# A change to a kernel

A Trainium2 kernel in raw Bass. Each change is traced through the code before it is run; then its result is given, and at the end why.

## The inputs

From the reference program:

~~~python
D_MODEL = 1024
BATCH = 1
SEQ = 512
DEPTH = 1
HEAD_DIM = 64
SSD_HEADS = 16
SSD_GROUPS = 2
SSD_STATE = 128
SSD_CONV = 4
SSD_CHUNK = 128
SSD_WIDTH = SSD_HEADS * HEAD_DIM
SSD_BC_WIDTH = SSD_GROUPS * SSD_STATE
SSD_XBC_WIDTH = SSD_WIDTH + 2 * SSD_BC_WIDTH
FOX_HEADS = 16
FOX_WIDTH = FOX_HEADS * HEAD_DIM
Q_BLOCK = 128
MIX_WIDTH = SSD_WIDTH + FOX_WIDTH
D_FF = 2816
FFN_CONV = 3
NORM_EPS = 1e-6
Z_END = SSD_WIDTH
XBC_END = Z_END + SSD_XBC_WIDTH
DT_END = XBC_END + SSD_HEADS
Q_END = DT_END + FOX_WIDTH
K_END = Q_END + FOX_WIDTH
V_END = K_END + FOX_WIDTH
IN_COLS = V_END + FOX_HEADS
PLE_DIM = 256
EPS = 1e-6
RET_HEADS = 4
RET_DK = 128
RET_DV = 128
RET_CHUNK = 128
SWA_HEADS = 8
SWA_KV_HEADS = 2
SWA_GROUP = SWA_HEADS // SWA_KV_HEADS
SWA_HD = 64
WINDOW = 128
N_GROUPS = 4
EXPERTS_PER_GROUP = 8
N_EXPERTS = N_GROUPS * EXPERTS_PER_GROUP
EXPERT_FF = 256
TOP_K = 2
RET_QK = RET_HEADS * RET_DK
RET_V = RET_HEADS * RET_DV
SWA_Q = SWA_HEADS * SWA_HD
def setup_inputs(seed=0):
    out = dict(first_inputs(seed))
    for name, value in second_inputs(seed + 1).items():
        if name != "x":
            out[name + "_2"] = value
    return out
def setup_inputs(seed=0):
    import zlib
    import numpy as np
    out = dict(_drawn_inputs(seed))
    spreads = {}
    factors = {'fox_q_norm_w': 6.348,
     'fox_k_norm_w': 5.681,
     'ffn_conv_b': 2.714,
     'mix_norm_g_2': 3.065,
     'ret_gn_g_2': 5.331,
     'ret_gn_b_2': 5.211,
     'q_norm_g_2': 8.0,
     'k_norm_g_2': 6.74,
     'attn_sinks_2': 115.165,
     'ffn_norm_g_2': 2.806,
     'b_router_group_2': 18.085,
     'b_router_expert_2': 6.475,
     'ple_gate_norm_g_2': 38.424,
     'ple_norm_g_2': 125.081}
    for name, (base, spread) in spreads.items():
        noise = np.random.default_rng([zlib.crc32(name.encode()), seed]).standard_normal(out[name].shape)
        drawn = base * np.exp(spread * noise) if base else spread * noise
        out[name] = jnp.asarray(drawn.astype(out[name].dtype))
    for name, factor in factors.items():
        out[name] = (out[name] * factor).astype(out[name].dtype)
    return out
~~~

## The kernel

This version passes the check below. Parts that the changes do not touch are left out, as marked.

~~~python
from contextlib import ExitStack
import numpy as np
import concourse.bass as bass
from concourse import mybir
F32 = mybir.dt.float32
F32R = mybir.dt.float32r
BF16 = mybir.dt.bfloat16
I32 = mybir.dt.int32
ALU = mybir.AluOpType
ACT = mybir.ActivationFunctionType
AX = mybir.AxisListType
P = 128
S = 512
T = S // P
D = 1024
DC = D // P
EPS = 1e-6
NEG = -1e30
HD = 64
H1 = 16
# ... lines 21 to 61 left out
class Chain:
    def __init__(self, eng, sem):
        self.eng, self.sem, self.n = eng, sem, 0
    def mark(self, ins):
        self.n += 1
        ins.then_inc(self.sem, 1)
        return self.n
    def wait(self, n=None):
        self.eng.wait_ge(self.sem, self.n if n is None else n)
    def link(self, ins):
        self.mark(ins)
        self.wait()
def bass_two_blocks(nc, x, cst_d, rows_d, mats_d, bias_d, ident_d, identb_d, maskT_d, maskL_d, sel_d, rb_d, tri_d,
                    pT_d, wstream, wexp, out):
    ctx = ExitStack()
    with ctx:
        def sem(name):
            return ctx.enter_context(nc.semaphore(name))
        base = 16512
        def at(name, shape, dt, off):
            return nc.alloc_sbuf_tensor_at(name, shape, dt, offset=base + int(off * 1024))
        ctx.enter_context(nc.sbuf_tensor("slab", [P, (229344 - 16512) // 4 - 32], F32))
        X = at("X", [P, T, D], F32, 0)
# ... lines 85 to 94 left out
        A = 67.25
# ... lines 96 to 105 left out
        rows = at("rows", [P, 7, S], F32, A + 92)
# ... lines 107 to 112 left out
        yt = at("yt", [P, 512], F32, A + 126)
        BR = at("BR", [P, S], F32R, A + 128)
        tok = at("tok", [P, 4, T, 32], F32, A + 130)
# ... lines 116 to 121 stand in the diff
        qT = at("qT", [P, DC, S], F32, A)
        kT = at("kT", [P, DC, S], F32, A + 16)
        MIXh1 = at("MIXh1", [P, DC, S], F32R, A + 64)
        MIXl1 = at("MIXl1", [P, DC, S], F32R, A + 80)
        Pb = at("Pb", [P, 2, 1280], F32, A + 112)
        PT = at("PT", [P, 1280], F32, A + 122)
# ... lines 128 to 130 left out
        fst = at("fst", [P, 3, 2, 4], F32, A + 131)
# ... lines 132 to 199 left out
        pTl = at("pTl", [P, 2, S], F32R, A + 112)
        ple = at("ple", [P, T, D], F32, A + 32)
        psq = at("psq", [P, 2 * T, 512], F32, A + 64)
# ... lines 203 to 208 stand in the diff
        def bset(s):
            return ps[:, 4 * s:4 * s + 4, :]
        x_loaded, misc_loaded = [sem(f"x_loaded{t}") for t in range(T)], sem("misc_loaded")
        raw_full = [sem(f"raw_full{i}") for i in range(RING)]
        hi_ready, lo_ready, unit_used = sem("hi_ready"), sem("lo_ready"), sem("unit_used")
        act_c, dve_c, pool_c = sem("act_c"), sem("dve_c"), sem("pool_c")
        n_ss, n_ms, n_rstd, n_xn, n_tr, n_hi, ht_lo = [sem(s) for s in "n_ss n_ms n_rstd n_xn n_tr n_hi ht_lo".split()]
        cvA, cvD, xbc_ready, z_done = [sem(s) for s in "cvA cvD xbc_ready z_done".split()]
        dtf_v, dtf_e, dtf_s, dtf_l, dtf_cs, br_hi, br_lo, dte_a, dte_d, tok_mm, tok_ready, ddg, dec_mm = [
            sem(s) for s in ("dtf_v dtf_e dtf_s dtf_l dtf_cs br_hi br_lo dte_a dte_d tok_mm tok_ready "
                             "ddg dec_mm").split()]
        xs_tr, xs_ready, cb_mm, cb_ready, xdw, st_mm, st_ready, bc_mm, ncum, dcy, sc_ready, yd_mm, yo_mm, y_done = [
            sem(s) for s in ("xs_tr xs_ready cb_mm cb_ready xdw st_mm st_ready bc_mm ncum dcy sc_ready yd_mm yo_mm "
                             "y_done").split()]
        mix_tr, mix_hi, mix_lo = [sem(s) for s in "mix_tr mix_hi mix_lo".split()]
        qkv_copied, qk_ss, qk_ln, qk_n, qk_tr = [
            sem(s) for s in "qkv_copied qk_ss qk_ln qk_n qk_tr".split()]
# ... lines 226 to 234 stand in the diff
                             "yr_hi yr_lo").split()]
        rvar, rpow, s_tr = [
            sem(s) for s in "rvar rpow s_tr".split()]
        sx_l = sem("sx_l")
        m_t, m_r, m_s, sbias_loaded = [
            sem(s) for s in "m_t m_r m_s sbias_loaded".split()]
        xg_f, xg_st, mb_ready, rk_mm, map_ready, map_mm, sidx_ready, eov_ready, x_tr, xt_h, xt_l, xe_zero = [
            sem(s) for s in ("xg_f xg_st mb_ready rk_mm map_ready map_mm sidx_ready eov_ready x_tr xt_h xt_l xe_zero"
                             ).split()]
        e_h, e_tr, e_hT, dn_mm, ye_a, ye_b, skip, xw_ready = [
            sem(s) for s in "e_h e_tr e_hT dn_mm ye_a ye_b skip xw_ready".split()]
        y_add = sem("y_add")
        xe_full = [sem(f"xe_full{i}") for i in range(2)]
        ye_st = [sem(f"ye_st{i}") for i in range(2)]
        dn_full = [sem(f"dn_full{i}") for i in range(2)]
# ... lines 250 to 256 stand in the diff
            c0 = COLS[name][0] + i
            return cst[:, c0:c0 + n]
        def col_at(name, i):
            return col(name, i) if isinstance(i, int) else cst[:, bass.ds(COLS[name][0] + i, 1)]
        def act_split(act, u, n=1):
            for i in range(u, u + n):
# ... lines 263 to 265 left out
                act.activation(hi[:, i % RING, :], raw[:, i % RING, :], ACT.Copy).then_inc(hi_ready, 1)
        def dve_split(dve, u, n=1):
            for i in range(u, u + n):
                dve.wait_ge(hi_ready, i + 1)
                dve.tensor_tensor(lo[:, i % RING, :], raw[:, i % RING, :], hi[:, i % RING, :].bitcast(F32),
                                  ALU.subtract).then_inc(lo_ready, 1)
# ... lines 272 to 295 left out
        def act_norm(act, n, xnb, wname):
            for t in range(T):
                if n == 0:
                    act.wait_ge(x_loaded[t], 16)
                else:
                    act.wait_ge(x_res, XRES(n, t))
                act.activation(xnb[:, t, :], X[:, t, :], ACT.Square, accum_out=small[:, t:t + 1]).then_inc(n_ss, 1)
            if n == 0:
                act.wait_ge(misc_loaded, 80)
            for c in range(DC):
                act.wait_ge(n_tr, DC * n + c + 1)
                act.activation(HTh[:, c, :], ps[:, c, :], ACT.Identity,
                               scale=col(wname, c)).then_inc(n_hi, 1)
# ... lines 309 to 311 left out
        def norm_scale(dve, n, t, xnb):
            dve.wait_ge(n_rstd, T * n + t + 1)
            dve.tensor_scalar(xnb[:, t, :], X[:, t, :], small[:, 8 + t:9 + t], None, ALU.mult).then_inc(n_xn, 1)
        def norm_rest(dve, n, wname):
            for c in range(DC):
                dve.wait_ge(n_hi, DC * n + c + 1)
                dve.scalar_tensor_tensor(HTl[:, c, :], ps[:, c, :], col(wname, c), HTh[:, c, :].bitcast(F32),
                                         ALU.mult, ALU.subtract).then_inc(ht_lo, 1)
# ... lines 320 to 341 left out
        FG = ((1, ((3, 0),)), (0, ((2, 0), (0, 384))), (2, ((1, 0),)))
        NG_ = len(FG)
        FOFF = (0, 128, 384, 768)
        PTB = ((3, 0), (4, 0), (5, 0), (4, 384))
# ... lines 346 to 348 left out
        def PE_B2(pe):
# ... lines 350 to 412 left out
            for g in range(SKV):
                pe.wait_ge(qT_done, DC + g + 1)
# ... lines 415 to 418 left out
            pe.wait_ge(qT_done, DC + 4)
            pe.wait_ge(kT_done, DC + SKV)
            def scores(h):
                r = slice(HD * (h % 2), HD * (h % 2) + HD)
                if h:
                    pe.wait_ge(sx_l, h)
                for i, (bank, o, n) in enumerate(SB):
                    mm = pe.matmul(ps[:, bank, o:o + n], sqT[r, h // 2, i * P:(i + 1) * P],
                                   skT[r, h // 4, (i + 1) * P - n:(i + 1) * P], start=True, stop=True)
                mm.then_inc(fx_qk, 1)
            def values(h):
                pe.wait_ge(fx_pA, H1 + h + 1)
                pe.wait_ge(fx_pD, H1 + h + 1)
# ... lines 432 to 443 left out
            for h in range(SH):
# ... lines 445 to 448 left out
                pe.wait_ge(fx_pn, NG_ * H1 + h + 1)
                if h:
                    pe.wait_ge(fx_pA, H1 + h)
                    pe.wait_ge(fx_pD, H1 + h)
# ... lines 453 to 455 left out
                tr.then_inc(fx_t, 1)
# ... lines 457 to 479 left out
        def ACT_B2(act, w, ch):
# ... lines 481 to 496 left out
            for h in range(RH):
                act.wait_ge(yr_t, h + 1)
                act.activation(yrh[:, h, :], ryt[:, h, :], ACT.Copy).then_inc(yr_hi, 1)
            w.beside(U["gr0"] + 8, [copy(skv[:, j, :], ps[:, j, 0:256], "skv") for j in range(4)])
            w.upto(U["gr1"] + 7)
            for c in range(4):
                act.wait_ge(s_tr, c + 1)
                act.activation(sqT[:, c, :], ps[:, 4 + c, :], ACT.Identity, scale=small[:, 19:20]).then_inc(qT_done, 1)
            def weights(h):
                act.wait_ge(fx_nm, NG_ * H1 + h + 1)
                for i in range(T):
                    n = P if i == 0 else 2 * P
                    act.activation(sPb[:, h % 2, SO[i]:SO[i] + n], sPb[:, h % 2, SO[i]:SO[i] + n], ACT.Exp,
                                   bias=sfst[:, 1, h % 2, i:i + 1], accum_out=sfst[:, 2, h % 2, i:i + 1])
                act.activation(sfst[:, 3, h % 2, :], sfst[:, 1, h % 2, :], ACT.Exp, bias=col("sink", h)).then_inc(fx_exp, 1)
            def transposed(h):
                act.wait_ge(fx_t, H1 + h + 1)
                if h:
                    act.wait_ge(fx_pv, H1 + h)
                act.activation(sPT[:, 0:512], ps[:, 2, :], ACT.Copy).then_inc(fx_pA, 1)
            def output(h):
                act.wait_ge(fx_pv, H1 + h + 1)
                act.activation(ysh[:, h // 2, :], ps[:, 4 + h // 2 % 2, :], ACT.Copy).then_inc(fx_hi, 1)
# ... lines 520 to 536 left out
            for b in range(2):
                w.upto((U["so1"], U["mo0"])[b] + 4)
                for j in range(4):
                    act.wait_ge(m_t, 4 * b + j + 1)
                    act.activation(MTh[:, 4 * b + j, :], t1[:, j, :], ACT.Copy).then_inc(mix_hi, 1)
# ... lines 542 to 544 left out
        def DVE_B2(dve, w, ch):
# ... lines 546 to 566 left out
            for h in range(RH):
                dve.wait_ge(cb_mm, 2 + h + 1)
                dve.tensor_tensor(per_chunk(sT[:, h, :]), per_chunk(ps[:, 4 + h, :]),
                                  DM[:, 0, h:h + 1, :].broadcast_to([P, T, P]), ALU.mult).then_inc(cb_ready, 1)
# ... lines 571 to 625 left out
            for h in range(RH):
                dve.wait_ge(yr_hi, h + 1)
                dve.tensor_tensor(yrl[:, h, :], ryt[:, h, :], yrh[:, h, :].bitcast(F32), ALU.subtract).then_inc(yr_lo, 1)
            w.upto(U["gr1"] + 7)
            for g in range(SKV):
                dve.wait_ge(s_tr, 5 + g)
                dve.tensor_scalar(skT[:, g, :], ps[:, 4 + g, :], col("skw"), None, ALU.mult).then_inc(kT_done, 1)
            def logits(h):
                dve.wait_ge(fx_qk, NG_ * H1 + h + 1)
                dve.wait_ge(sbias_loaded, 16)
                if h >= 2:
                    dve.wait_ge(fx_t, H1 + h - 1)
                b_ = h % 2
                i1 = dve.tensor_tensor(sPb[:, b_, 0:128], ps[:, 0, 256:384], sbias[:, h, 128:256], ALU.add)
                i1 = dve.tensor_tensor(sPb[:, b_, 128:384], ps[:, 0, 0:256], sbias[:, h, :], ALU.add)
                i1 = dve.tensor_tensor(sPb[:, b_, 384:896].rearrange("p (i n) -> p i n", i=2),
                                       ps[:, 1, :].rearrange("p (i n) -> p i n", i=2),
                                       sbias[:, h:h + 1, :].broadcast_to([P, 2, 256]), ALU.add)
                i1.then_inc(sx_l, 1)
                dve.wait_ge(sx_l, h + 1)
                dve.tensor_reduce(sfst[:, 0, b_, 0:1], sPb[:, b_, 0:128], AX.X, ALU.max)
                ch.link(dve.tensor_reduce(sfst[:, 0, b_, 1:4], sPb[:, b_, 128:896].rearrange("p (i n) -> p i n", i=3),
                                          AX.X, ALU.max))
                dve.tensor_scalar(sfst[:, 1, b_, :], sfst[:, 0, b_, :], col("sink", h), -1.0, ALU.max, ALU.mult
                                  ).then_inc(fx_nm, 1)
            def transposed(h):
                dve.wait_ge(fx_t, H1 + h + 1)
                if h:
                    dve.wait_ge(fx_pv, H1 + h)
                dve.tensor_copy(sPT[:, 512:896], ps[:, 3, 0:384]).then_inc(fx_pD, 1)
            def normalize(h):
                b_ = h % 2
                dve.wait_ge(fx_exp, NG_ * H1 + h + 1)
                ch.link(dve.tensor_tensor(sfst[:, 2, b_, :], sfst[:, 2, b_, :], sfst[:, 3, b_, :], ALU.add))
                ch.link(dve.reciprocal(sfst[:, 4, b_, :], sfst[:, 2, b_, :]))
                dve.tensor_scalar(sPb[:, b_, 0:128], sPb[:, b_, 0:128], sfst[:, 4, b_, 0:1], None, ALU.mult)
                v3 = sPb[:, b_, 128:896].rearrange("p (i n) -> p i n", i=3)
                dve.tensor_tensor(v3, v3, sfst[:, 4, b_, 1:4].unsqueeze(2).broadcast_to([P, 3, 256]), ALU.mult
                                  ).then_inc(fx_pn, 1)
            def output(h):
                pr = h // 2
                dve.wait_ge(fx_hi, H1 // 2 + pr + 1)
                dve.tensor_tensor(ysl[:, pr, :], ps[:, 4 + pr % 2, :], ysh[:, pr, :].bitcast(F32),
                                  ALU.subtract).then_inc(fx_lo, 1)
# ... lines 670 to 681 left out
            def merge(b, then1, then2):
# ... lines 683 to 698 left out
                for j in range(4):
                    dve.wait_ge(mix_hi, DC + 4 * b + j + 1)
                    dve.tensor_tensor(MTl[:, 4 * b + j, :], t1[:, j, :], MTh[:, 4 * b + j, :].bitcast(F32),
                                      ALU.subtract).then_inc(mix_lo, 1)
# ... lines 703 to 718 left out
        def POOL_B2(pool):
# ... lines 720 to 724 left out
            pool.tensor_tensor(rrs[:, :], rrs[:, :], small[:, 48:49].broadcast_to([P, T * RH]), ALU.pow).then_inc(rpow, 1)
# ... lines 726 to 814 left out
        def ACT_MOE(act, w, ch):
            act.wait_ge(x_res, 17)
            act.wait_ge(p_loaded, 16)
            act.activation(pTh[:, :, :], pTf[:, :, :], ACT.Copy).then_inc(p_hi, 1)
# ... lines 819 to 821 left out
            act.activation(R[:, 2, :, 0:4], R[:, 1, :, 0:4], ACT.Exp).then_inc(r_e, 1)
            act.wait_ge(r_d, 3)
            act.activation(R[:, 10, :, 0:1], R[:, 9, :, 0:1], ACT.Exp).then_inc(r_e, 1)
            for b in range(2):
                act.wait_ge(unit_used, FIRST[f"ple{b}"] + 2)
                for t in range(T):
                    act.activation(psq[:, b * T + t, :], ps[:, 4 + t, :], ACT.Square,
                                   accum_out=small[:, 24 + 2 * t + b:25 + 2 * t + b])
                    act.activation(ple[:, t, b * 512:(b + 1) * 512], ps[:, 4 + t, :], ACT.Copy).then_inc(b2c, 1)
                w.upto(MOE_AT + (6, 8)[b])
            def xt(k_, par):
                act.wait_ge(x_tr, k_ + 1)
                act.activation(XTh[par][:, :, :], ps[:, 0:2, :].rearrange("p b (c r) -> p (b c) r", c=4), ACT.Copy
                               ).then_inc(xt_h, 1)
            xt(0, 0)
            def store(m, par, stored):
# ... lines 838 to 840 left out
                act.activation(Ye[:, par, 0:512], ps[:, 6, :], ACT.Copy).then_inc(ye_a, 1)
# ... lines 842 to 857 left out
            tiles(act, body)
            store(TILES - 1, 0, (TILES // 2) * 16)
            for i in range(2):
# ... lines 861 to 867 stand in the diff
            act.wait_ge(raw_full[sl], n * 16 + 16 * ((MOE_AT + c) // RING + 2))
            act.wait_ge(unit_used, n * 8 + (MOE_AT + c + 1))
            act.activation(hi[:, sl, :], raw[:, sl, :], ACT.Copy).then_inc(hi_ready, 1)
        def split2(dve, n, c):
            sl = (MOE_AT + c) % RING
            dve.wait_ge(hi_ready, n * 8 + (MOE_AT + 8 + c + 1))
            dve.tensor_tensor(lo[:, sl, :], raw[:, sl, :], hi[:, sl, :].bitcast(F32), ALU.subtract).then_inc(lo_ready, 1)
# ... lines 875 to 885 left out
        def DVE_MOE(dve, w, ch):
# ... lines 887 to 890 left out
            dve.tensor_tensor(pTl[:, :, :], pTf[:, :, :], pTh[:, :, :].bitcast(F32), ALU.subtract).then_inc(p_lo, 1)
# ... lines 892 to 894 left out
            dve.tensor_tensor(L, ps[:, 0, 0:4 * 36].rearrange("p (t n) -> p t n", t=T),
                              rb[:, 0:36].unsqueeze(1).broadcast_to([P, T, 36]), ALU.add).then_inc(r_d, 1)
            dve.wait_ge(r_d, 1)
            def first_of(v, n, k0, idx0=36):
                m = R[:, k0, :, 0:1]
                oh = R[:, k0 + 1, :, 0:n]
                ch.link(dve.tensor_reduce(m, v, AX.X, ALU.max))
                ch.link(dve.tensor_tensor(oh, v, m.broadcast_to([P, T, n]), ALU.is_ge))
                ch.link(dve.tensor_tensor(oh, oh, rb[:, 36:36 + n].unsqueeze(1).broadcast_to([P, T, n]), ALU.mult))
                ch.link(dve.tensor_reduce(R[:, k0 + 2, :, 0:1], oh, AX.X, ALU.max))
                ch.link(dve.tensor_tensor(oh, oh, R[:, k0 + 2, :, 0:1].broadcast_to([P, T, n]), ALU.is_equal))
                return m, oh
            gmax, g1 = first_of(L[:, :, 0:4], 4, 11)
            dve.tensor_tensor(R[:, 1, :, 0:4], L[:, :, 0:4], gmax.broadcast_to([P, T, 4]), ALU.subtract).then_inc(r_d, 1)
# ... lines 909 to 917 left out
            dve.tensor_tensor(R[:, 9, :, 0:1], m2, m1, ALU.subtract).then_inc(r_d, 1)
# ... lines 919 to 964 left out
            dve.tensor_tensor(rowof[:, :, :, :], tile1[:, :, :].unsqueeze(2).broadcast_to([P, 2 * T, 2, TILES]),
                              which.unsqueeze(3).broadcast_to([P, 2 * T, 2, TILES]), ALU.mult).then_inc(map_ready, 1)
# ... lines 967 to 974 left out
            def xt(k_, par):
                dve.wait_ge(xt_h, k_ + 1)
                dve.tensor_tensor(XTl[par][:, :, :], ps[:, 0:2, :].rearrange("p b (c r) -> p (b c) r", c=4),
                                  XTh[par][:, :, :].bitcast(F32), ALU.subtract).then_inc(xt_l, 1)
# ... lines 979 to 1010 left out
            dve.wait_ge(prow_loaded, 16)
            for t in range(T):
# ... lines 1013 to 1019 stand in the diff
                    dve.scalar_tensor_tensor(X[:, t, :], YG[:, k_ * T + t, :], R[:, 6, t, 2 + k_:3 + k_], X[:, t, :],
                                             ALU.mult, ALU.add).then_inc(x_res, 1)
# ... lines 1022 to 1028 left out
        def DVE_PLE(dve, w, ch):
# ... lines 1030 to 1032 left out
            for b in range(2):
                for t in range(T):
                    cc = slice(b * 512, (b + 1) * 512)
# ... lines 1036 to 1038 left out
                    dve.tensor_tensor(X[:, t, cc], X[:, t, cc], ple[:, t, cc], ALU.add).then_inc(out_ready, 1)
# ... lines 1040 to 1079 left out
        def _(sp):
            for t in range(T):
                sp.dma_start(X[:, t, :], x[t * P:(t + 1) * P, :]).then_inc(x_loaded[t], 16)
# ... lines 1083 to 1127 left out
            for t in range(T):
                sp.wait_ge(out_ready, 4 + t + 1)
                sp.dma_start(out[t * P:(t + 1) * P, :], X[:, t, :]).then_inc(out_stored, 16)
            sp.wait_ge(out_stored, 16 * T)
        @block.tensor
        def _(pe):
# ... lines 1134 to 1173 left out
            for i, r in enumerate((3, 2, 5)):
                for t in range(T):
                    tr = pe.transpose(ps[:, 7, (i * T + t) * 32:(i * T + t + 1) * 32], rows[0:32, r, t * P:(t + 1) * P],
                                      ident[0:32, 0:32])
            tr.then_inc(tok_mm, 1)
# ... lines 1179 to 1185 stand in the diff
                pe.wait_ge(xs_ready, 10)
                if g == 1:
                    pe.wait_ge(y_add, 4)
                    pe.wait_ge(dcy, 8)
                    pe.wait_ge(yo_done, 3)
# ... lines 1191 to 1197 left out
                def bcast(i):
# ... lines 1199 to 1201 left out
                    if i == 1:
                        pe.wait_ge(yo_done, 3 * g + 1)
# ... lines 1204 to 1206 left out
                    pe.matmul(ps[:, b, :], sel[0:64, h, :], BR[0:64, :], start=True, stop=False)
# ... lines 1208 to 1213 left out
                for i in range(8):
# ... lines 1215 to 1218 left out
                    if i == 0:
                        pe.wait_ge(xdw, g + 1)
                        pe.wait_ge(dec_cp, 1)
# ... lines 1222 to 1227 left out
            pe.wait_ge(yo_done, 6)
# ... lines 1229 to 1244 left out
            for c in range(DC):
                for i, src in enumerate((q, k)):
                    if c >= 4:
                        pe.wait_ge((qT_done, kT_done)[i], c - 3)
# ... lines 1249 to 1252 left out
                        tr = pe.transpose(ps[:, 4 * i + c % 4, t * P:(t + 1) * P], src[:, t, c * P:(c + 1) * P],
                                          ident[:, :])
                    tr.then_inc(qk_tr, 1)
# ... lines 1256 to 1272 stand in the diff
                pe.wait_ge(fx_pA, h + 1)
                pe.wait_ge(fx_pD, h + 1)
                pr = h // 2
                if pr >= 2:
                    pe.wait_ge(fx_lo, pr - 1)
                for j in range(T):
                    mm = pe.matmul(ps[HD * (h % 2):HD * (h % 2) + HD, 6 + pr % 2, j * P:S], v[:, j, h * HD:(h + 1) * HD],
                                   PT[:, PTO[j]:PTO[j] + S - j * P], start=(j == 0), stop=(j == T - 1))
                mm.then_inc(fx_pv, 1)
            for g in range(NG_):
# ... lines 1283 to 1294 stand in the diff
                        pe.wait_ge(fx_pA, h)
                        pe.wait_ge(fx_pD, h)
                    for i, _o in FG[g][1]:
                        for j in range(i + 1):
                            bank, o = PTB[j]
                            tr = pe.transpose(ps[:, bank, o + (i - j) * P:o + (i - j + 1) * P],
                                              Pb[:, h % 2, FOFF[i] + j * P:FOFF[i] + (j + 1) * P], ident[:, :])
                tr.then_inc(fx_t, 1)
# ... lines 1303 to 1339 left out
        def _(act):
# ... lines 1341 to 1347 left out
            act.wait_ge(sel_loaded, 16)
            act.activation(sel[:, :, :], selF[:, :, :], ACT.Copy).then_inc(sel_ready, 1)
            ch.mark(act.activation(small[:, 18:19], col("qw"), ACT.Copy, scale=HD ** -0.5))
            ch.mark(act.activation(small[:, 19:20], col("sqw"), ACT.Copy, scale=HD ** -0.5))
# ... lines 1352 to 1354 left out
            def conv_x(b, m):
                def piece():
# ... lines 1357 to 1360 left out
                    act.activation(acc[:, m, :], ps[:, 4 * (b // 2) + m, :], ACT.Identity,
                                   scale=col("cw", 4 * kk + 3), bias=col("cb", kk)).then_inc(cvA, 1)
# ... lines 1363 to 1371 left out
            def gates_exp():
                act.wait_ge(dtf_v, 2)
                act.activation(rows[:, 2, :], rows[:, 1, :], ACT.Exp).then_inc(dtf_e, 1)
                act.activation(small[:, 16:17], col("alog"), ACT.Exp).then_inc(dtf_e, 1)
            def gates_log():
                act.wait_ge(dtf_s, 1)
# ... lines 1378 to 1384 stand in the diff
                                   bias=end, scale=-1.0).then_inc(dte_a, 1)
                act.activation(small[0:H1, 20:24], rows[0:H1, 2, P - 1:S:P], ACT.Exp).then_inc(dte_a, 1)
            w.beside(U["xbc1"] + 2, [gates_exp, conv_x(0, 0), conv_x(0, 1), gates_log, conv_x(0, 2), conv_x(0, 3)])
# ... lines 1388 to 1393 left out
            for m in range(10):
# ... lines 1395 to 1401 left out
                act.activation(dst, src, ACT.Copy).then_inc(xs_ready, 1)
            act.wait_ge(tok_ready, 1)
            act.activation(tok[:, 3, :, :], tok[:, 1, :, :], ACT.Exp).then_inc(etok, 1)
# ... lines 1405 to 1407 left out
            for h in range(H1):
# ... lines 1409 to 1411 left out
                for c in range(T):
                    ins = act.activation(SC[:, h % 4, c * P:(c + 1) * P], ps[:, h % 2, c * P:(c + 1) * P], ACT.Exp,
                                         bias=tok[:, 1, c, h:h + 1])
                ins.then_inc(dcy, 1)
            act.wait_ge(y_done, 8)
            for g in range(2):
                for t in range(T):
                    ins = act.activation((xw, xd)[g][:, t, :], Y1[:, t, g * 512:(g + 1) * 512], ACT.Square,
                                         accum_out=small[:, 24 + 2 * t + g:25 + 2 * t + g])
            ins.then_inc(ys_ss, 1)
            for c in range(DC):
                act.wait_ge(mix_tr, c + 1)
                act.activation(MIXh0[:, c, :], ps[:, 4 + c % 4, :], ACT.Identity, scale=col("nssd", c)).then_inc(mix_hi, 1)
            def copy_qkv(b, t):
                def piece():
# ... lines 1427 to 1429 left out
                    act.activation((q, k, v)[b // 2][:, t, (b % 2) * 512:(b % 2 + 1) * 512], ps[:, 4 * (b % 2) + t, :],
                                   ACT.Copy).then_inc(qkv_copied, 1)
# ... lines 1432 to 1438 left out
            act.activation(qst[:, :, :, :], qst3[:, :, :, :], ACT.Exp, scale=-0.5).then_inc(qk_ln, 1)
# ... lines 1440 to 1442 left out
            w.upto(U["out0"] + 8)
            for c in range(DC):
                act.wait_ge(qk_tr, 2 * c + 1)
# ... lines 1446 to 1458 stand in the diff
                if h:
                    act.wait_ge(fx_pv, h)
                act.activation(PT[:, 0:512], ps[:, 3, :], ACT.Copy).then_inc(fx_pA, 1)
            def output(h):
                act.wait_ge(fx_pv, h + 1)
                act.activation(MIXh1[:, h // 2, :], ps[:, 6 + h // 2 % 2, :], ACT.Copy).then_inc(fx_hi, 1)
# ... lines 1465 to 1480 stand in the diff
            w.upto(U["up0"] + 8)
            act_norm(act, 1, xnF, "nffn")
            w.upto(U["up1"] + 8)
            def split8(u0):
                for c in range(RING):
# ... lines 1486 to 1488 left out
                    act.activation(hi[:, sl, :], raw[:, sl, :], ACT.Copy).then_inc(hi_ready, 1)
                    yield
            def conv_f(b, s_, m):
                f = b * 2 + (m if m < 2 else FF // P + m - 2)
                act.activation(facc[:, m, :], ps[:, 4 * s_ + m, :], ACT.Identity, scale=col_at("fw", f * 3 + 2),
                               bias=col_at("fb", f)).then_inc(ffA, 1)
            def post_f(b, s_, pump):
# ... lines 1496 to 1504 left out
                for m in range(2):
# ... lines 1506 to 1510 left out
                    act.activation(dst, fg[:, m, :] if isinstance(b, int) else fg[:, m:m + 1, :], ACT.Copy).then_inc(ff_hi, 1)
# ... lines 1512 to 1531 left out
        def _(dve):
# ... lines 1533 to 1552 left out
            def gates_rows():
                dve.wait_ge(n_tr, 8)
                ch.link(dve.memset(rows[:, ONE, :], 1.0))
                dve.wait_ge(unit_used, U["z0"])
                dve.tensor_scalar(rows[:, V, :], ps[:, 4, :], col("dtb"), col("sgn"), ALU.add, ALU.mult).then_inc(dtf_v, 1)
                dve.wait_ge(dtf_v, 1)
                dve.scalar_tensor_tensor(rows[:, E0, :], rows[:, V, :], -1.0, rows[:, V, :], ALU.mult, ALU.min
                                         ).then_inc(dtf_v, 1)
            def gates_rounding():
                dve.wait_ge(dtf_e, 2)
                dve.tensor_scalar(rows[:, S1, :], rows[:, E, :], 1.0, None, ALU.add).then_inc(dtf_s, 1)
                dve.wait_ge(dtf_s, 1)
                ch.mark(dve.scalar_tensor_tensor(rows[:, Q, :], rows[:, S1, :], 1.0, rows[:, E, :], ALU.subtract, ALU.subtract))
                ch.link(dve.reciprocal(rows[:, RC, :], rows[:, S1, :]))
                ch.link(dve.tensor_tensor(rows[:, Q, :], rows[:, Q, :], rows[:, RC, :], ALU.mult))
            def gates_sums():
                dve.wait_ge(dtf_l, 1)
                ch.link(dve.tensor_tensor(rows[:, E0, :], rows[:, E0, :], rows[:, Q, :], ALU.subtract))
                ch.link(dve.scalar_tensor_tensor(rows[:, S1, :], rows[:, V, :], 0.0, rows[:, E0, :], ALU.max, ALU.add))
                ch.link(dve.tensor_scalar(small[:, 17:18], small[:, 16:17], col("asg"), None, ALU.mult))
                ch.link(dve.tensor_scalar(rows[:, Q, :], rows[:, S1, :], small[:, 17:18], None, ALU.mult))
                for c in range(T):
                    cc = slice(c * P, (c + 1) * P)
                    dve.tensor_tensor_scan(rows[0:64, 2, cc], rows[0:64, ONE, cc], rows[0:64, Q, cc], 0.0,
                                           ALU.mult, ALU.add).then_inc(dtf_cs, 1)
                dve.tensor_tensor_scan(rows[64:128, 2, :], rows[64:128, ONE, :], rows[64:128, Q, :], 0.0,
                                       ALU.mult, ALU.add).then_inc(dtf_cs, 1)
# ... lines 1580 to 1587 stand in the diff
                    ins = dve.tensor_scalar(rows[0:H1, Q, c * H1:(c + 1) * H1], ident[0:H1, 0:H1],
                                            small[0:H1, 20 + c:21 + c], None, ALU.mult)
                ins.then_inc(ddg, 1)
# ... lines 1591 to 1597 left out
            for g in range(2):
                dve.wait_ge(cb_mm, g + 1)
                dve.wait_ge(sel_ready, 1)
# ... lines 1601 to 1604 left out
            dve.tensor_copy(decB, ps[:, 4, 0:4 * H1]).then_inc(dec_cp, 1)
            w.upto(U["q0"] + 8)
            dve.wait_ge(xs_ready, 10)
            dve.wait_ge(etok, 1)
            dve.tensor_scalar(tok[:, 1, :, :], tok[:, 1, :, :], -1.0, None, ALU.mult).then_inc(ncum, 1)
            dve.wait_ge(tok_ready, 1)
            dve.wait_ge(dec_cp, 1)
            def heads(a):
                return a.rearrange("p (h e) -> p h e", h=8)
            def per_head(a):
                return a.unsqueeze(2).broadcast_to([P, 8, HD])
            for g in range(2):
                G = slice(g * 512, (g + 1) * 512)
                hs = slice(8 * g, 8 * g + 8)
# ... lines 1619 to 1638 left out
                for c in range(1, T):
# ... lines 1640 to 1642 left out
                    dve.tensor_tensor(heads(yt[:, :]), heads(ps[:, c, :]), per_head(tok[:, 3, c, hs]),
                                      ALU.mult).then_inc(yo_done, 1)
                    dve.wait_ge(yo_done, 3 * g + c)
# ... lines 1646 to 1670 left out
            for c in range(DC):
                dve.wait_ge(mix_hi, c + 1)
                dve.scalar_tensor_tensor(MIXl0[:, c, :], ps[:, 4 + c % 4, :], col("nssd", c), MIXh0[:, c, :].bitcast(F32),
                                         ALU.mult, ALU.subtract).then_inc(mix_lo, 1)
            def squares(b, t):
                def piece():
# ... lines 1677 to 1680 left out
                    ch.mark(dve.tensor_reduce(qst[:, b // 2, t, 8 * (b % 2):8 * (b % 2) + 8],
                                              heads(sqr[:, t % 2, :]), AX.X, ALU.add))
# ... lines 1683 to 1694 left out
            def scale_qk(i, t):
                def piece():
                    src = (q, k)[i][:, t, :].rearrange("p (h e) -> p h e", h=H1)
                    ins = dve.tensor_tensor(src, src, qst3[:, i, t, :].unsqueeze(2).broadcast_to([P, H1, HD]), ALU.mult)
                    if (i, t) == (1, T - 1):
                        ins.then_inc(qk_n, 1)
                return piece
            w.beside(U["out0"], [scale_qk(i, t) for i in range(2) for t in range(T)])
            w.upto(U["out0"] + 8)
# ... lines 1704 to 1755 stand in the diff
                    def piece():
                        dve.wait_ge(unit_used, FIRST[name] + UNITS[name])
                        dve.tensor_tensor(X[:, t, b * 512:(b + 1) * 512], X[:, t, b * 512:(b + 1) * 512],
# ... lines 1759 to 1769 left out
            def split8(u0):
                for c in range(RING):
                    sl = (U["up0"] + c) % RING
                    dve.wait_ge(hi_ready, u0 + (c + 1))
                    dve.tensor_tensor(lo[:, sl, :], raw[:, sl, :], hi[:, sl, :].bitcast(F32), ALU.subtract
                                      ).then_inc(lo_ready, 1)
                    yield
            def post_f(b, s_, pump):
                for m in range(4):
                    f = b * 2 + (m if m < 2 else FF // P + m - 2)
                    dve.wait_ge(ffA, b * 4 + (m + 1))
                    for j in (1, 0):
# ... lines 1782 to 1785 left out
                        if j:
                            ins.then_inc(ff_c, 1)
                            pump()
                            dve.wait_ge(ff_c, b * 4 + (m + 1))
# ... lines 1790 to 1796 left out
                for m in range(2):
                    dve.wait_ge(ff_hi, b * 2 + (m + 1))
                    if isinstance(b, int):
                        dve.tensor_tensor(gl[:, 2 * b + m, :], fg[:, m, :], gh[:, 2 * b + m, :].bitcast(F32),
                                          ALU.subtract).then_inc(ff_lo, 1)
                    else:
                        dve.tensor_tensor(gl[:, bass.ds(b * 2 + m, 1), :], fg[:, m:m + 1, :],
                                          ghF[:, bass.ds(b * 2 + m, 1), :], ALU.subtract).then_inc(ff_lo, 1)
# ... lines 1805 to 1822 left out
        def _(pool):
            pool.memset(small[:, 12:16], -0.5).then_inc(pool_c, 1)
            pool.memset(small[:, 48:56], -0.5).then_inc(pool_c, 1)
# ... lines 1826 to 1831 stand in the diff
                return a.unsqueeze(2).broadcast_to([P, 8, HD])
            pool.wait_ge(xs_ready, 8)
            pool.wait_ge(xs_tr, 8)
            for g in range(2):
                G = slice(g * 512, (g + 1) * 512)
                if g:
                    pool.wait_ge(st_mm, 3)
                    pool.wait_ge(etok, 1)
# ... lines 1840 to 1847 left out
            for g in range(2):
                G = slice(g * 512, (g + 1) * 512)
                for t in range(2 * g, T):
                    pool.wait_ge(y_add, T * g + t + 1)
                    pool.tensor_tensor(Y1[:, t, G], Y1[:, t, G], zs[:, t, G], ALU.mult).then_inc(y_done, 1)
# ... lines 1853 to 1859 stand in the diff
def _columns(inputs):
    f = lambda n: np.asarray(inputs[n], np.float32)
    out = np.zeros((P, NCST), np.float32)
# ... lines 1863 to 1892 left out
    put("dskip", np.broadcast_to(f("ssd_d")[0], (P, H1)))
    put("gng", chunks(f("ret_gn_g_2")[0]))
    put("gnb", chunks(f("ret_gn_b_2")[0]))
    put("sink", np.broadcast_to(f("attn_sinks_2")[0], (P, SH)))
# ... lines 1897 to 1899 left out
def _units(inputs):
# ... lines 1901 to 1911 left out
    for u in range(2):
        for j in range(4):
            rows = slice((4 * u + j) * P, (4 * u + j + 1) * P)
# ... lines 1915 to 1944 left out
def _arrays(inputs):
# ... lines 1946 to 1954 left out
    bias = np.where(((rel >= 0) & (rel < P))[:, None, :], -slopes[None, :, None] * rel[:, None, :].astype(np.float64), NEG)
# ... lines 1956 to 1992 left out
~~~

## The check

Each version is built for the chip and then run in the instruction-level simulator with its race detector on. The run must end, and the outputs must be finite and agree with the reference within bounds. A version can fail by a data race, a semaphore race, a deadlock, NaN or inf, wrong values, a read of memory that it has not written, or a refusal by the build. The simulator fills memory that was never written with NaN and refuses most reads of bytes that still belong to an earlier tile. The race detector takes semaphore waits and drains, with what follows from them, as order. Queue order serves between TensorE's matmuls and transposes, except in the row-tile case below; on another engine it does not order a compute instruction's write after an earlier compute instruction's read, whatever the distance. It also counts as data races, when nothing orders them, two engines on one PSUM bank and 32-partition quadrant, reads included; two matmuls from different row tiles of one tiling mode into one bank and quadrant; and two Pool instructions in which different Q7 cores both read or both write the same 16 partitions, the cores being counted from each operand's start partition. A wait on an engine's compute instruction covers its earlier compute instructions. Most reads of SBUF or PSUM bytes last written under another tensor's name are refused, padding included.

## Change 1, to the kernel above

~~~diff
--- before.py
+++ after.py
@@ -116,6 +116,7 @@
         decB = small[:, 64:128]
         sel = at("sel", [P, H1, P], F32R, A + 132)
         selF = at("selF", [P, H1, P], F32, A + 108)
+        fcb = at("fcb", [P, 4, S], F32, A + 132)
         q = at("q", [P, T, D], F32, A + 64)
         k = at("k", [P, T, D], F32, A + 80)
         v = at("v", [P, T, D], F32, A + 96)
@@ -203,6 +204,7 @@
         prow = at("prow", [P, D], F32, A + 96)
         psg = at("psg", [P, T, 512], F32, A + 84)
         xn4 = at("xn4", [P, T, D], F32, A + 64)
+        fc_d = nc.dram_tensor("fc_d", [H1, S], F32, kind="Internal").ap()
         xg_d = nc.dram_tensor("xg_d", [S, D], F32, kind="Internal").ap()
         ye_d = nc.dram_tensor("ye_d", [2 * S, D], F32, kind="Internal").ap()
         ps = ctx.enter_context(nc.psum_tensor("ps", [P, 8, 512], F32))
@@ -226,9 +228,10 @@
         fx_qk, fx_nm, fx_exp, fx_pn, fx_t, fx_pA, fx_pD, fx_pv, fx_hi, fx_lo = [
             sem(s) for s in "fx_qk fx_nm fx_exp fx_pn fx_t fx_pA fx_pD fx_pv fx_hi fx_lo".split()]
         x_res = sem("x_res")
+        fc_st, fcb_full = sem("fc_st"), [sem(f"fcb_full{i}") for i in range(4)]
         ys_ss, ys_ms, ys_rs, ys_n = [sem(s) for s in "ys_ss ys_ms ys_rs ys_n".split()]
-        yo_done, dec_cp, qT_done, kT_done, etok, sel_loaded, sel_ready, sel_z, ff_c = [
-            sem(s) for s in "yo_done dec_cp qT_done kT_done etok sel_loaded sel_ready sel_z ff_c".split()]
+        yo_done, dec_cp, qT_done, kT_done, etok, sel_loaded, sel_ready, ff_c = [
+            sem(s) for s in "yo_done dec_cp qT_done kT_done etok sel_loaded sel_ready ff_c".split()]
         ffA, ffD, ff_sg, ff_g, ff_hi, ff_lo = [sem(s) for s in "ffA ffD ff_sg ff_g ff_hi ff_lo".split()]
         b2c, mats_loaded, rq_x, rk_tr, kz_ready, ry_mm, yr_t, yr_hi, yr_lo = [
             sem(s) for s in ("b2c mats_loaded rq_x rk_tr kz_ready ry_mm yr_t "
@@ -250,7 +253,6 @@
         r_d, r_e, route_loaded, e_sg, p_loaded, p_hi, p_lo, ple_done, p_sg = [
             sem(s) for s in "r_d r_e route_loaded e_sg p_loaded p_hi p_lo ple_done p_sg".split()]
         prow_loaded, out_ready, out_stored = [sem(s) for s in "prow_loaded out_ready out_stored".split()]
-        yg = [sem(f"yg{t}") for t in range(T)]
         block_cm = nc.Block()
         block = block_cm.__enter__()
         def col(name, i=0, n=1):
@@ -861,7 +863,7 @@
                 act.wait_ge(ye_st[i], 16 * (TILES // 2 + 1 - i))
             for t in range(T):
                 act.dma_start(YG[:, :, :].rearrange("p (k t) d -> p k t d", k=2)[:, :, t, :],
-                              ye_d.rearrange("(k t p) d -> p k t d", k=2, t=T)[:, :, t, :]).then_inc(yg[t], 16)
+                              ye_d.rearrange("(k t p) d -> p k t d", k=2, t=T)[:, :, t, :]).then_inc(x_loaded[t], 16)
             ACT_PLE(act, w)
         def split1(act, n, c):
             sl = (MOE_AT + c) % RING
@@ -1013,7 +1015,7 @@
                 dve.scalar_tensor_tensor(ple[:, t, :], ple[:, t, :], small[:, 40 + t:41 + t], prow[:, :],
                                          ALU.mult, ALU.mult).then_inc(ple_done, 1)
             for t in range(T):
-                dve.wait_ge(yg[t], 16)
+                dve.wait_ge(x_loaded[t], 32)
                 for k_ in range(2):
                     if k_:
                         dve.wait_ge(x_res, 24 + 2 * t + 1)
@@ -1179,7 +1181,7 @@
             pe.wait_ge(ddg, 1)
             pe.matmul(ps[:, 4, 0:4 * H1], rows[0:H1, 6, 0:P], rows[0:H1, 4, 0:4 * H1],
                       start=True, stop=True).then_inc(dec_mm, 1)
-            pe.wait_ge(br_lo, 2)
+            pe.wait_ge(br_lo, 1)
             pe.wait_ge(sel_ready, 1)
             for g in range(2):
                 pe.wait_ge(xw_ready, g + 1)
@@ -1256,17 +1258,15 @@
             def scores(h, g):
                 r = slice(HD * (h % 2), HD * (h % 2) + HD)
                 if h == 0:
-                    pe.wait_ge(sel_z, 1)
                     pe.wait_ge(qT_done, 8)
                     pe.wait_ge(kT_done, 8)
                 else:
-                    pe.wait_ge(fx_exp, NG_ * (h - 1) + g + 1)
+                    pe.wait_ge(fx_nm, NG_ * (h - 1) + g + 1)
                 bank, parts = FG[g]
                 for i, o in parts:
                     n = (i + 1) * P
                     pe.matmul(ps[:, bank, o:o + n], qT[r, h // 2, i * P:(i + 1) * P], kT[r, h // 2, 0:n],
                               start=True, stop=False)
-                    pe.matmul(ps[:, bank, o:o + n], sel[:, h, :], BR[:, 0:n], start=False, stop=False)
                     mm = pe.matmul(ps[:, bank, o + n - P:o + n], identb[:, :], maskL[:, :], start=False, stop=True)
                 mm.then_inc(fx_qk, 1)
             def values(h):
@@ -1283,12 +1283,10 @@
                 scores(0, g)
             for h in range(H1):
                 if h + 1 < H1:
-                    scores(h + 1, 0)
-                    scores(h + 1, 1)
+                    for g in range(NG_):
+                        scores(h + 1, g)
                 if h:
                     values(h - 1)
-                if h + 1 < H1:
-                    scores(h + 1, 2)
                 for g in range(NG_):
                     pe.wait_ge(fx_pn, NG_ * h + g + 1)
                     if g == 0 and h:
@@ -1378,7 +1376,7 @@
                 act.activation(rows[:, 1, :], rows[:, 3, :], ACT.Ln).then_inc(dtf_l, 1)
             def gates_decay():
                 act.wait_ge(dtf_cs, 5)
-                act.activation(BR[:, :], rows[:, 2, :], ACT.Copy).then_inc(br_hi, 1)
+                act.activation(BR[0:64, :], rows[0:64, 2, :], ACT.Copy).then_inc(br_hi, 1)
                 for c in range(T):
                     end = rows[0:32, 2, c * P + P - 1:c * P + P]
                     act.activation(rows[0:32, 5, c * P:(c + 1) * P], rows[0:32, 2, c * P:(c + 1) * P], ACT.Exp,
@@ -1446,13 +1444,10 @@
                 act.activation(qT[:, c, :], ps[:, c % 4, :], ACT.Identity, scale=small[:, 18:19]).then_inc(qT_done, 1)
             def weights(h, g):
                 act.wait_ge(fx_nm, NG_ * h + g + 1)
-                if h >= 2:
-                    act.wait_ge(fx_t, h - 1)
-                bank, parts = FG[g]
-                for i, o in parts:
-                    n = (i + 1) * P
-                    ins = act.activation(Pb[:, h % 2, FOFF[i]:FOFF[i] + n], ps[:, bank, o:o + n], ACT.Exp,
-                                         bias=fst[:, 0, h % 2, i:i + 1], accum_out=fst[:, 1, h % 2, i:i + 1])
+                for i, _o in FG[g][1]:
+                    pb = Pb[:, h % 2, FOFF[i]:FOFF[i] + (i + 1) * P]
+                    ins = act.activation(pb, pb, ACT.Exp, bias=fst[:, 0, h % 2, i:i + 1], scale=-1.0,
+                                         accum_out=fst[:, 1, h % 2, i:i + 1])
                 ins.then_inc(fx_exp, 1)
             def transposed(h):
                 act.wait_ge(fx_t, h + 1)
@@ -1465,16 +1460,12 @@
             for g in range(NG_):
                 weights(0, g)
             for h in range(H1):
-                if h:
-                    transposed(h - 1)
                 if h + 1 < H1:
-                    weights(h + 1, 0)
-                    weights(h + 1, 1)
-                if h + 1 < H1:
-                    weights(h + 1, 2)
+                    for g in range(NG_):
+                        weights(h + 1, g)
+                transposed(h)
                 if h and h % 2 == 0:
                     output(h - 1)
-            transposed(H1 - 1)
             output(H1 - 1)
             w.upto(U["out0"] + 16)
             w.upto(U["out1"] + 16)
@@ -1580,8 +1571,7 @@
             def gates_decay():
                 dve.wait_ge(dtf_cs, 5)
                 dve.wait_ge(br_hi, 1)
-                for r in (slice(32, 64), slice(96, 128)):
-                    dve.tensor_tensor(BR[r, :], rows[r, 2, :], BR[r, :].bitcast(F32), ALU.subtract).then_inc(br_lo, 1)
+                dve.tensor_tensor(BR[32:64, :], rows[32:64, 2, :], BR[32:64, :].bitcast(F32), ALU.subtract).then_inc(br_lo, 1)
                 dve.wait_ge(dte_a, 5)
                 dve.tensor_tensor(rows[0:32, 5, :], rows[0:32, 5, :], rows[0:32, S1, :], ALU.mult).then_inc(dte_d, 1)
                 for c in range(T):
@@ -1704,52 +1694,48 @@
             for c in range(DC):
                 dve.wait_ge(qk_tr, 2 * c + 2)
                 dve.tensor_scalar(kT[:, c, :], ps[:, 4 + c % 4, :], col("kw"), None, ALU.mult).then_inc(kT_done, 1)
-            def maxima(h, g):
+            def logits(h, g):
                 dve.wait_ge(fx_qk, NG_ * h + g + 1)
-                if h >= 2:
-                    dve.wait_ge(fx_exp, NG_ * (h - 1))
+                if g == 0:
+                    dve.wait_ge(fcb_full[h % 4], 16 * (h // 4 + 1))
+                    if h >= 2:
+                        dve.wait_ge(fx_t, h - 1)
                 bank, parts = FG[g]
                 for i, o in parts:
-                    ins = dve.tensor_reduce(fst[:, 0, h % 2, i:i + 1], ps[:, bank, o:o + (i + 1) * P], AX.X, ALU.max,
-                                            negate=True)
+                    n = (i + 1) * P
+                    ins = dve.tensor_tensor_reduce(Pb[:, h % 2, FOFF[i]:FOFF[i] + n], ps[:, bank, o:o + n], fcb[:, h % 4, 0:n],
+                                                   -1.0, 3e38, ALU.add, ALU.min, fst[:, 0, h % 2, i:i + 1])
                 ins.then_inc(fx_nm, 1)
-            def normalize(h, g):
-                dve.wait_ge(fx_exp, NG_ * h + g + 1)
-                parts = FG[g][1]
-                for i, _o in parts:
-                    ins = dve.reciprocal(fst[:, 2, h % 2, i:i + 1], fst[:, 1, h % 2, i:i + 1])
-                ch.link(ins)
-                for i, _o in parts:
-                    ins = dve.tensor_scalar(Pb[:, h % 2, FOFF[i]:FOFF[i] + (i + 1) * P], Pb[:, h % 2, FOFF[i]:FOFF[i] + (i + 1) * P],
-                                            fst[:, 2, h % 2, i:i + 1], None, ALU.mult)
-                ins.then_inc(fx_pn, 1)
-            def head(h):
-                maxima(h, 0)
-                maxima(h, 1)
-                normalize(h, 0)
-                normalize(h, 1)
-                maxima(h, 2)
-                normalize(h, 2)
+            def normalize(h):
+                dve.wait_ge(fx_exp, NG_ * h + NG_)
+                ch.link(dve.reciprocal(fst[:, 2, h % 2, :], fst[:, 1, h % 2, :]))
+                for _bank, parts in FG:
+                    for i, _o in parts:
+                        pb = Pb[:, h % 2, FOFF[i]:FOFF[i] + (i + 1) * P]
+                        ins = dve.tensor_scalar(pb, pb, fst[:, 2, h % 2, i:i + 1], None, ALU.mult)
+                    ins.then_inc(fx_pn, 1)
             def transposed(h):
                 dve.wait_ge(fx_t, h + 1)
                 if h:
                     dve.wait_ge(fx_pv, h)
-                dve.tensor_copy(PT[:, 512:1024], ps[:, 4, :])
-                dve.tensor_copy(PT[:, 1024:1280], ps[:, 5, 0:256]).then_inc(fx_pD, 1)
+                dve.tensor_copy(PT[:, 512:1280], ps[:, 4:6, :].rearrange("p b n -> p (b n)")[:, 0:768]).then_inc(fx_pD, 1)
             def output(h):
                 pr = h // 2
                 dve.wait_ge(fx_hi, pr + 1)
                 dve.tensor_tensor(MIXl1[:, pr, :], ps[:, 6 + pr % 2, :], MIXh1[:, pr, :].bitcast(F32),
                                   ALU.subtract).then_inc(fx_lo, 1)
-            head(0)
+            for g in range(NG_):
+                logits(0, g)
+            normalize(0)
             for h in range(H1):
-                if h:
-                    transposed(h - 1)
                 if h + 1 < H1:
-                    head(h + 1)
-                if h > 1 and h % 2:
-                    output(h - 2)
-            transposed(H1 - 1)
+                    for g in range(NG_):
+                        logits(h + 1, g)
+                transposed(h)
+                if h + 1 < H1:
+                    normalize(h + 1)
+                if h and h % 2 == 0:
+                    output(h - 1)
             output(H1 - 1)
             def residual(name, s_, b):
                 def make(t):
@@ -1826,6 +1812,8 @@
             pool.wait_ge(pool_c, 2)
             pool_norm(pool, 0)
             pool.dma_start(selF[:, :, :], sel_d).then_inc(sel_loaded, 16)
+            pool.wait_ge(dtf_cs, 5)
+            pool.dma_start(fc_d, rows[64:64 + H1, 2, :]).then_inc(fc_st, 16)
             def heads(a):
                 return a.rearrange("p (h e) -> p h e", h=8)
             def per_head(a):
@@ -1853,7 +1841,11 @@
             pool.wait_ge(ys_ms, 1)
             pool.tensor_tensor(small[:, 40:48], small[:, 32:40], small[:, 48:56], ALU.pow).then_inc(ys_rs, 1)
             pool.wait_ge(bc_mm, 16)
-            pool.memset(sel[0:64, :, :].bitcast(F32), 0.0).then_inc(sel_z, 1)
+            pool.wait_ge(fc_st, 16)
+            for h in range(H1):
+                if h >= 4:
+                    pool.wait_ge(fx_nm, NG_ * (h - 3))
+                pool.dma_start(fcb[:, h % 4, :], fc_d[h:h + 1, :].broadcast_to([P, S])).then_inc(fcb_full[h % 4], 16)
             pool_norm(pool, 1)
             POOL_B2(pool)
         block_cm.__exit__(None, None, None)
~~~

### Trace

1. Hunks in order.
- a. New `fcb` [P,4,S] F32 at A+132, the offset of `sel`.
- b. New DRAM tensor `fc_d` [16,512].
- c. Semaphores `fc_st`, `fcb_full[0..3]` added; `sel_z` and `yg` removed.
- d. The YG loads increment `x_loaded[t]`; DVE waits for 32.
- e. PE waits `br_lo` 1 instead of 2.
- f. PE `scores`: `sel_z` wait and the sel×BR matmul go; waits `fx_nm` instead of `fx_exp`; all three groups of h+1 precede `values(h-1)`.
- g. ACT writes only `BR[0:64]`.
- h. ACT `weights`: Exp in place on `Pb`, scale -1, no `fx_t` wait, no PSUM read; `transposed(h)` follows `weights(h+1)`.
- i. DVE writes only `BR[32:64]`, one `br_lo` increment.
- j. DVE `logits` (bank + `fcb` into `Pb`, min into `fst[:,0]`), whole-head `normalize`, one copy of banks 4-5, new loop order.
- k. Pool stores `rows[64:80,2]` to `fc_d`, then broadcasts rows into `fcb` slot h%4; the `sel` memset goes.

2. Space and aliasing (a). `fcb` is 4·512·4 = 8192 bytes; `sel` is 16·128·4 = 8192. No growth. Can a `fcb` write overtake a read of `sel`? Pool waits `bc_mm` 16 before the loop, the wait that guarded the old memset of `sel`; the increment line is left out, and 2×8 `bcast` calls give 16. The remaining printed reader is `sel[0:64, h, :]` in `bcast`. Each `fcb` slot is written whole under its own name before `fcb_full` releases DVE.

3. Reuse of `x_loaded` (d). SP's load brings it to 16, and ACT waits on 16 in `act_norm` n=0. ACT itself issues the second increment much later, after that wait, so the wait for 16 has one possible source. DVE's 32 needs both DMAs. Any other waiters on 16 in left-out lines of norm 0 precede the MoE phase by data flow.

4. `BR` and `br_lo` (e, g, i). One increment, one wait for 1. The reader `BR[0:64, :]` sees ACT's rows 0-31 and DVE's rows 32-63; `br_lo` follows `br_hi` 1. The only printed reader of `BR[64:128]` was the removed matmul.

5. The store to `fc_d` (k). `dtf_cs` counts four chunk scans and then the scan of `rows[64:128, 2, :]`: 5 covers the writer. Does anything overwrite `rows` while the DMA reads? `rows` starts at A+92, 2 KiB a row, so row 2 is A+96..98. That is `v[:, 0, 0:512]`, as `v` is at A+96. It is written by `copy_qkv` b=4, t=0 on ACT, on all partitions. `fc_st` has one waiter: Pool, after `ys_ms`, the pow that increments `ys_rs`, and `bc_mm`. After that wait Pool only issues the `fcb` DMAs, which DVE first observes in `logits(0,0)`.

6. What precedes that `v` write? ACT program order: `y_done` 8, `ys_ss`, `mix_tr`, then `copy_qkv`. `y_done` and `ys_rs` come from Pool compute instructions issued after the DMA and before `pool.wait_ge(fc_st, 16)`. The Trainium skill, "DMA: Bandwidth & Descriptors", states that the completion semaphore, at its full increment, is the ordering an author has. A later Pool compute instruction does not show that the DMA finished reading. `logits(0,0)` needs `fx_qk`, which needs `qT_done` 8, which ACT increments after `copy_qkv`. So the `fc_st` wait reaches ACT only after the `v` write. The waits of `copy_qkv` (1427-1429) are left out; they predate `fc_st`, and Pool's only path from `fc_st` is through `fcb_full`. Pool's DMAs in that stretch may also exist in left-out lines 1840-1847, but no printed ACT line waits for one. The DMA read of A+96..98, partitions 64-79, and ACT's write of `v` stand unordered.

7. Earlier overwriters of A+96..98. SSD buffers in lines 107-112 are left out. In the old code every reader of row 2 was ACT or PE; the DMA is a new reader, and no wait on `fc_st` exists on ACT, DVE or PE.

8. `fcb` ring. h=0..3 fill slots 0..3 to 16. h=4 waits `fx_nm` 3, the last `logits(0,·)`, so slot 0 is read out. h=15 waits 36 = `logits(11,2)`, slot 3. DVE waits 16·(h//4+1): h=15 gives 64 on slot 3. The next increment of a slot follows DVE's wait through `fx_nm`. Ordered.

9. Score banks 1, 0, 2. `scores(h,g)` waits `fx_nm` 3(h-1)+g+1, the end of `logits(h-1,g)`, now the only reader. In bank 0, parts (2,0) and (0,384): the second `start=True` comes after the first group's mask matmul, so no open group is cleared.

10. `Pb` and `fst`. `logits(h,0)` waits `fx_t` h-1, the transposes of head h-2, same slot; these follow `fx_pn`, `normalize(h-2)` and `fx_exp` 3(h-2)+3, so ACT's reads of `fst[:,0]` are done. `weights(h,g)` writes `fst[:,1]` after `fx_nm`, and the reciprocal of h-2 was linked. `normalize` waits 3h+3, covering all four columns. `fx_pn` gets 3 a head, 48 in all, matching `NG_ * H1`.

11. Deadlock? Trip 0: PE `scores(1)` needs `logits(0)`; transposes 0 need `normalize(0)`. DVE `logits(1)` needs `scores(1)`. Trip 1: PE `scores(2)` needs `logits(1)`; `values(0)` needs `transposed(0)` on both; ACT does `weights(1)` first, needing `logits(1)`. DVE `logits(2)` needs `fx_t` 1. Trip 5: `values(4)`, pr=2, needs `fx_lo` 1, from DVE trip 2 `output(1)`, after ACT trip 2 `output(1)`, needing `fx_pv` 2 from PE trip 2. DVE trip 15: `transposed(15)` needs `fx_pv` 15, issued before transposes 15. No cycle.

12. Banks 6/7. DVE `output(h-1)` reads bank 6+pr%2 after `fx_hi`; PE rewrites it after `fx_lo` pr-1. ACT copies bank 3, DVE banks 4-5, 768 columns equal to the old two copies; PE rewrites them after `fx_pA`, `fx_pD` h.

13. Values. If `tensor_tensor_reduce` yields -(s+fc) with min accumulated, Exp of -pb + min is exp(x - max). The Trainium skill does not say how this instruction takes its arguments. One PSUM input only. The old code added `sel[64:128]`×`BR` hi and lo; equality with rows 64-79 rests on left-out host code, and 64+h fits the hi/lo layout.

14. Weighing. Rings, banks and counts close. The open item is step 6: the store's read of `rows` row 2 has no chain from `fc_st` to the write of `v` over the same bytes. In time the DMA ends long before, but the detector goes by waits, so a report is expected on any schedule. A build refusal of the new DVE instruction is possible and would come earlier, but no printed line supports it. The forecast is a data race.

Verdict before the run: it fails with a data race (chance of passing: 27 in 100).

### Result

The version failed with a data race.

~~~text
RaceCondition: Single-core race (core 0)
WRITE(xd_70) without proper synchronization with prior op READ(rows_69) that updates fc_st to 16, but this WRITE only waited on fc_st >= 0. The prior op is SDMA packets on SWDGE queue 0 (qPoolDynamic) engines 0,1,2,3,4,5,6,7,8,9,10,11,12,13,14,15 (#1 on engine 0).
Prior Instruction I-12748 :  PL DMACopy wait:S[dtf_cs]>=5 out=[dt.float32@fc_d_set:[[512, 16], [1, 512]]] in=[dt.float32@rows_69_set+230400:[[3584, 16], [1, 512]]] queue=qPoolDynamic mode=Copy oob_is_err=True cce_op=AluOpType.bypass single_packet=False ant_dge_precooked=False  update:S[fc_st]+=16
Current Instruction I-10155 : DVE TensorTensor out=[dt.float32@xd_70_set+1024:[[2048, 128], [1, 512]]] in=[dt.float32@xs_62_set+2048:[[4096, 128], [1, 512]], dt.float32@tok_78_set+64:[[512, 128], [1, 8], [0, 64]]] op=AluOpType.mult 
~~~

## Trying a fix

Steps 6 and 7 name the unordered read of `rows` row 2, but take ACT's write of `v` as its partner. The message's writer is DVE. Its `xd` offset 1024 on a 512-element row is `xd[:, 2, :]`, and its inputs are `xs[:, 2, 0:512]` and `tok[:, 0, 2, 0:8]`, repeated 64 times as by `per_head`, so the left-out write is likely in the `g` loop after that helper. The read offset 230400 is 64·3584 + 1024: partition 64, row 2. The added `pool.dma_start(fc_d, ...)` made this read, and only Pool waits for `fc_st`. DVE must wait for 16 before that loop. Later writers of these bytes must already follow the `xd` write, so one wait there serves them too.

~~~diff
--- before.py
+++ after.py
@@ -1600,4 +1600,5 @@
             dve.wait_ge(tok_ready, 1)
             dve.wait_ge(dec_cp, 1)
+            dve.wait_ge(fc_st, 16)
             def heads(a):
                 return a.rearrange("p (h e) -> p h e", h=8)
~~~

The wait puts DVE's `xd` writes after the completed store, and ACT's `v` write follows through `y_add` and `y_done`. No cycle arises: the store needs `dtf_cs` 5, which DVE's scans supply earlier. `fc_st` still gets one increment of 16, and space is unchanged. The remaining risk is a hidden second fault: the operand meaning of `tensor_tensor_reduce`, or a left-out later writer over `fcb` that waited only for PE's old reads of `sel`. A pass is likelier. Chance of passing: 75 in 100.

The patched version passed the check.

The pass confirms that the store completes before the `xd` write once DVE waits. It does not show where in the left-out lines that write stands, which the try inferred; the patched version was not run on a chip. The patch cures the race and keeps the whole change. DVE gives up overlapping the loop's start with the store. The wait could also stand after `hs = slice(8 * g, 8 * g + 8)`.

## Why change 1 failed

The rule comes from the Trainium skill, "DMA: Bandwidth & Descriptors": an engine's later write is ordered after a DMA's read where a wait on the DMA's full completion count reaches that write; here none reached it. Before the change the printed readers of row 2 were compute engines, and DVE's waits on `br_hi`, `dte_a`, its own `dec_cp` and, likely, `tok_ready` covered them. A chip is exposed too: a late read would put `xd` values into `fc_d` and so into `fcb`.

The trace in hindsight. Steps 5 and 6 decided the outcome, though they paired the unguarded read with a later writer. Step 7 named no writer, although the try counts it with step 6; it left earlier overwriters open because their allocations are left out; the message settles that one exists.

Step 7 is false in "every reader of row 2 was ACT or PE": DVE read `rows[r, 2, :]` in `gates_decay`. Step 4 is false in "The only printed reader of `BR[64:128]` was the removed matmul": the old DVE subtraction, which the change also cut, read `BR[96:128, :]`.

Step 5 is false in "Pool only issues the `fcb` DMAs": `pool_norm(pool, 1)` and `POOL_B2` follow them. For the same reason step 6 is false in "Pool's only path from `fc_st` is through `fcb_full`": `POOL_B2` increments `rpow` after that wait, though too late to order either write. Step 6 also goes too far in giving `y_done` to Pool alone: the printed loop `for t in range(2 * g, T)` supplies 4 + 2 = 6 of the 8 increments, and the other two stand in left-out lines. Its conclusion holds, because the change adds no wait on `fc_st` outside Pool.

Steps 2, 3 and 13 rested on left-out lines. The patched version settles them in the simulator, with the build doubt about `tensor_tensor_reduce`. Step 14's "ends long before" is a guess, not run.

To carry over. When a change adds a DMA that reads a buffer whose bytes an engine later overwrites, under the same name or another, check that a wait on the DMA's full completion count, or another wait or a drain that covers its read, reaches each such write, directly or through an earlier write that it already follows. A late wait on the issuing engine does not order earlier writes on other engines.
